# A change to a kernel

A Trainium2 kernel in raw Bass. Each change is traced through the code before it is run; then its result is given, and at the end why.

## The inputs

From the reference program:

~~~python
D_MODEL = 1024
BATCH = 1
SEQ = 2048
DEPTH = 1
DEC_BATCH = 8
DEC_SEQ = 1
PAST_LEN = 512
PAGE_SIZE = 128
PLE_DIM = 256
LRU_WIDTH = 512
LRU_BLOCKS = 8
LRU_BLOCK = LRU_WIDTH // LRU_BLOCKS
CONV_WIDTH = 4
ATT_HEADS = 4
ATT_HD = 64
ATT_WIDTH = ATT_HEADS * 2 * ATT_HD
MIX_WIDTH = LRU_WIDTH + ATT_WIDTH
IN_WIDTH = 2 * LRU_WIDTH + 3 * ATT_WIDTH
SPLITS = (LRU_WIDTH, 2 * LRU_WIDTH, 2 * LRU_WIDTH + ATT_WIDTH, 2 * LRU_WIDTH + 2 * ATT_WIDTH)
ROT_DIM = ATT_HD // 4
ROPE_THETA = 500000.0
Q_BLOCK = 128
D_FF = -(-8 * D_MODEL // (3 * 256)) * 256
NEG_INF = -1e30
kernel_name = 'hymba_rglru_diffattn_decode_step'
~~~

The reference program's inputs, by name, type and shape:

~~~text
x_prompt: float32 [1, 2048, 1024]
x_sample: float32 [8, 1, 1024]
cache_k: float32 [1, 40, 128, 4, 128]
cache_v: float32 [1, 40, 128, 4, 128]
state_conv: float32 [1, 8, 3, 512]
state_h: float32 [1, 8, 512]
page_table: int32 [8, 4]
p_prompt: float32 [1, 1, 2048, 256]
p_sample: float32 [1, 8, 1, 256]
norm_pre_mix: float32 [1, 1024]
w_in: float32 [1, 1024, 2560]
conv_w: float32 [1, 4, 512]
conv_b: float32 [1, 512]
lru_w_a: float32 [1, 8, 64, 64]
lru_b_a: float32 [1, 8, 64]
lru_w_x: float32 [1, 8, 64, 64]
lru_b_x: float32 [1, 8, 64]
lru_L: float32 [1, 512]
lambda_q1: float32 [1, 64]
lambda_k1: float32 [1, 64]
lambda_q2: float32 [1, 64]
lambda_k2: float32 [1, 64]
subln_g: float32 [1, 128]
w_out: float32 [1, 1024, 1024]
norm_post_mix: float32 [1, 1024]
norm_pre_ffn: float32 [1, 1024]
ffn_w_gate: float32 [1, 1024, 2816]
ffn_w_up: float32 [1, 1024, 2816]
ffn_w_down: float32 [1, 2816, 1024]
norm_post_ffn: float32 [1, 1024]
ple_w_gate: float32 [1, 1024, 1024]
ple_w_proj: float32 [1, 256, 1024]
ple_norm: float32 [1, 1024]
~~~

## The kernel

This version passes the check below. Parts that the changes do not touch are left out, as marked.

~~~python
from contextlib import ExitStack
import numpy as np
import concourse.bass as bass
from concourse import mybir
F32 = mybir.dt.float32
F32R = mybir.dt.float32r
I32 = mybir.dt.int32
ALU = mybir.AluOpType
ACT = mybir.ActivationFunctionType
AX = mybir.AxisListType.X
P = 128
D = 1024
SEQ = 2048
GROUP = 512
GROUPS = SEQ // GROUP
TILES = GROUP // P
NS = 8
WIDE = GROUP + NS
KD = D // P
LRU = 512
LC = LRU // P
# ... lines 22 to 38 left out
    def __init__(self, eng, sem, base=0):
        self.eng, self.sem, self.base, self.n = eng, sem, base, 0
# ... lines 41 to 51 left out
def project(nc, io, split, pool_turn):
    ctx = ExitStack()
    sb = lambda name, shape, dt=F32: ctx.enter_context(nc.sbuf_tensor(name, shape, dt))
    sem = lambda name: nc.alloc_semaphore(name=name)
    CH = 10
    SLOTS = 4
    RAW = 2
    AHEAD = 2
# ... lines 60 to 62 left out
    Q, K, V = range(3)
    ROWS, STAGES = 4, 3
# ... lines 65 to 67 left out
    ORDER = [(Q, 0), (Q, 1), (Q, 2), (Q, 3), (K, 0), (V, 0), (K, 1), (V, 1), (K, 2), (V, 2), (K, 3), (V, 3)]
    def staged(i, which, t):
        return 12 * i + ORDER.index((which, t))
# ... lines 71 to 77 left out
        i, which, t = USES[n - ROWS]
# ... lines 79 to 82 left out
    with ctx:
        ident = sb("a_ident", [P, P])
# ... lines 85 to 117 left out
        rows = sb("a_rows", [P, ROWS, 512])
# ... lines 119 to 125 left out
        s_ri = sb("a_s_ri", [P, 2, LC, NS])
        banks = [ctx.enter_context(nc.psum_tensor(f"a_bank{n}", [P, 512], F32)) for n in range(8)]
# ... lines 128 to 133 stand in the diff
        consts_in = sem("a_consts_in")
        ready0 = sem("a_memsets")
        eps_ready = sem("a_eps_ready")
# ... lines 137 to 142 stand in the diff
        hn_ready = sem("a_hn_ready")
        tp_done = sem("a_transposed")
        hi_ready = sem("a_hT_hi")
        lo_ready = sem("a_hT_ready")
# ... lines 147 to 156 left out
        gate_free = sem("a_gate_free")
# ... lines 158 to 162 left out
        rows_out = [sem(f"a_rows_out{n}") for n in range(ROWS)]
        qk_turned = sem("a_qk_transposed")
        stage_hi = sem("a_stage_hi")
        stage_lo = sem("a_stage_lo")
# ... lines 167 to 180 left out
        x_v = io["x_prompt"].rearrange("b (g t p) d -> (b g) t p d", g=GROUPS, p=P)
# ... lines 182 to 199 left out
        def _(sp):
            def load_x(i, pair):
                sp.dma_start(x[:, 2 * pair:2 * pair + 2], x_v[i, 2 * pair:2 * pair + 2].rearrange("t p d -> p t d")).then_inc(x_in[pair], 16)
            def load_w(n):
                c = n % CH
# ... lines 205 to 211 stand in the diff
            for c in range(AHEAD):
                load_w(c)
# ... lines 214 to 228 left out
            for i in range(GROUPS):
                last = i == GROUPS - 1
                if last:
                    sp.wait_ge(hn_ready, 4 * i + 1)
                    sp.dma_start(x[0:NS, 0], io["x_sample"].rearrange("b s d -> (b s) d")).then_inc(x_in[0], 16)
# ... lines 234 to 319 left out
        def _(act):
            link = Chain(act, act_chain)
            def split_in(n):
                act.wait_ge(raw_in[n % RAW], 16 * (n // RAW + 1))
                if n >= SLOTS:
                    chunk_used(act, n - SLOTS)
                nc.scalar.activation(w[:, n % SLOTS, 0], raw[:, n % RAW], ACT.Copy).then_inc(w_hi, 1)
# ... lines 327 to 336 left out
            def gates(i, g):
# ... lines 338 to 340 left out
                nc.scalar.activation(ri[:, 0], GB[0][:], ACT.Tanh, bias=half_b[:, 0, g:g + 1], scale=0.5).then_inc(gate_free, 1)
                nc.scalar.activation(ri[:, 1], GB[1][:], ACT.Tanh, bias=half_b[:, 1, g:g + 1], scale=0.5).then_inc(gate_free, 1)
                act.wait_ge(gate_free, 2 * (LC * i + g + 1))
                nc.scalar.activation(u[:], ri[:, 0], ACT.Tanh, bias=half_sp[:, g:g + 1], scale=half_sp[:, g:g + 1])
# ... lines 345 to 357 stand in the diff
                col, n = t * P, P if t < TILES else NS
                for half in range(2):
# ... lines 360 to 362 left out
                    nc.scalar.activation(hT[:, 0, 4 * half:4 * half + 4, col:col + n],
                                         TB[half][:, 0:4 * n].rearrange("p (k t) -> p k t", k=4), ACT.Copy).then_inc(hi_ready, 1)
# ... lines 365 to 380 left out
            def raw_rows(i, which, t):
# ... lines 382 to 388 left out
                else:
                    act.wait_ge(sjob_done, 8 + which + 1)
                    nc.scalar.activation(rows[0:NS, n % ROWS], SB_[0:NS], ACT.Copy).then_inc(sjob_free, 1)
            def stage_first(i, which, t):
                m = staged(i, which, t)
# ... lines 394 to 400 stand in the diff
            for n in range(AHEAD):
                split_in(n)
            act.wait_ge(ready0, 1)
            for pair in range(2):
                norm_stats(0, pair)
            for t in range(TILES):
                hi_halves(0, t)
# ... lines 408 to 413 stand in the diff
                    if c == 0 and last:
                        sample_stats()
                    if c == 1 and last:
                        act.wait_ge(states_turned, 1)
                        v = TB[0][:, 0:4 * LC * NS].rearrange("p (j c b) -> p c j b", j=4, b=NS)
# ... lines 419 to 427 left out
                    if c in (5, 7):
                        which = (c - 5) // 2
                        for t in range(TILES + (last and which == Q)):
                            raw_rows(i, which, t)
                    if c == 7 and last:
                        act.wait_ge(states_turned, 2)
# ... lines 434 to 452 stand in the diff
                        split_in(CH * (i + 1) + 1)
                    raw_rows(i, V, t)
                    stage_first(i, V, t)
# ... lines 456 to 468 left out
            nc.scalar.activation(x[0:NS, 0, LRU:2 * LRU], TB[0][0:NS], ACT.Copy).then_inc(states_out, 1)
            nc.scalar.activation(x[0:LC, 1, LRU:LRU + P], TB[1][0:LC, 0:P], ACT.Copy).then_inc(states_out, 1)
        @block.vector
        def _(dve):
# ... lines 473 to 496 left out
            def split_lo(n):
                dve.wait_ge(w_hi, n + 1)
                V_.tensor_tensor(w[:, n % SLOTS, 1], raw[:, n % RAW], w[:, n % SLOTS, 0].bitcast(F32), ALU.subtract).then_inc(w_ready, 1)
# ... lines 500 to 514 left out
            def normed(i, t):
                n = P if t < TILES else NS
                if t % 2 == 0:
                    pair = slice(t, t + 2) if t < TILES else slice(t, t + 1)
                    dve.wait_ge(std_ready, 2 * i + t // 2 + 1)
                    link(V_.reciprocal(rstd[0:n, pair], ssq[0:n, pair]))
                if t >= 2:
                    dve.wait_ge(tp_done, 8 * i + 2 * (t - 1))
                else:
                    wait_if_any(dve, tp_done, 8 * i)
                V_.scalar_tensor_tensor(hn[0:n, t % 2], x[0:n, t % TILES], rstd[0:n, t:t + 1], gain[0:n], ALU.mult, ALU.mult).then_inc(hn_ready, 1)
            def lo_halves(i, t):
                col, n = t * P, P if t < TILES else NS
                for half in range(2):
                    dve.wait_ge(hi_ready, 8 * i + 2 * t + half + 1)
                    dst = hT[:, :, 4 * half:4 * half + 4, col:col + n]
                    V_.tensor_tensor(dst[:, 1], TB[half][:, 0:4 * n].rearrange("p (k t) -> p k t", k=4),
                                     dst[:, 0].bitcast(F32), ALU.subtract).then_inc(lo_ready, 1)
# ... lines 533 to 557 left out
                link(V_.tensor_tensor(t2, rt[0:n, 2], rt[0:n, 3], ALU.add))
                V_.nop().then_inc(rows_ready, 1)
# ... lines 560 to 566 stand in the diff
                    V_.nop().then_inc(rows_ready, 1)
            def over(v):
# ... lines 569 to 605 left out
            normed(0, 1)
            for t in range(TILES):
                lo_halves(0, t)
                if t < 2:
                    normed(0, t + 2)
# ... lines 611 to 616 stand in the diff
                    if c == 0 and last:
                        normed(i, TILES)
# ... lines 619 to 624 left out
                    if c in (5, 7):
                        which = (c - 5) // 2
# ... lines 627 to 633 stand in the diff
                    if c in (2, 3, 4, 6):
# ... lines 635 to 644 stand in the diff
                        split_lo(CH * (i + 1) + 1)
                    stage_second(i, V, t)
# ... lines 647 to 657 left out
        def _(pe):
            pe.wait_ge(norm_in, 32)
            def products(out, blocks, lhs, rhs, first=True, end=True):
                for k in range(blocks):
                    for n, (a, b) in enumerate(PRODUCTS):
                        ins = nc.tensor.matmul(out, lhs(k, a), rhs(k, b), start=first and k == 0 and n == 0,
                                               stop=end and k == blocks - 1 and n == 2)
                return ins
            def turn_x(i, t):
                n = P if t < TILES else NS
                pe.wait_ge(hn_ready, 4 * i + t + 1)
                for half in range(2):
                    wait_if_any(pe, lo_ready, max(8 * i + 2 * t + half - 1, 0))
                    if i and t < TILES and half:
                        pe.wait_ge(stage_lo, staged(i - 1, K, min(t + 1, 3)) + 1)
                    for k in range(4):
                        kk = 4 * half + k
                        ins = nc.tensor.transpose(TB[half][:, k * n:k * n + n], hn[0:n, t % 2, kk * P:kk * P + P], ident[0:n, 0:n])
                    ins.then_inc(tp_done, 1)
# ... lines 677 to 691 stand in the diff
                if i == 0 and g == 0:
                    pe.wait_ge(consts_in, 16 * N_CONST)
# ... lines 694 to 696 left out
                wait_if_any(pe, gate_free, 2 * (LC * i + g))
                nc.tensor.matmul(GB[0][:], gate_w[:, 0, g], xc[:, g], start=True, stop=True)
                nc.tensor.matmul(GB[1][:], gate_w[:, 1, g], xc[:, g], start=True, stop=True).then_inc(gate_done, 1)
            def feature_job(i, j, cols):
                s, f = (CH * i + j // 2) % SLOTS, j % 2
                wv = w[:, s].rearrange("p a (k n) -> p a k n", n=256)
                if j < 4:
                    if i:
                        pe.wait_ge(stage_lo, staged(i - 1, V, j) + 1)
# ... lines 706 to 709 left out
            def sample_job(i, j):
                s, f = (CH * i + j // 2) % SLOTS, j % 2
                wv = w[:, s].rearrange("p a (k n) -> p a k n", n=256)
                if j:
                    pe.wait_ge(sjob_free, j)
                else:
                    pe.wait_ge(lo_ready, 8 * GROUPS + 2)
                    pe.wait_ge(gate_free, 2 * LC * i)
                products(SB_[:, 0:NS], KD, lambda k, a: wv[:, a, k, f * P:f * P + P],
                         lambda k, b: hT[:, b, k, GROUP:WIDE]).then_inc(sjob_done, 1)
            def token_half(i, which, kh, t):
                wv = w[:, (CH * i + 4 + 2 * which + kh) % SLOTS].rearrange("p a (k n) -> p a k n", n=512)
# ... lines 722 to 727 left out
                out = ACC[t][:] if t < TILES else SB_[0:n]
                ins = products(out, 4, lambda k, a: hT[:, a, 4 * kh + k, col:col + n],
                               lambda k, b: wv[:, b, k, :], kh == 0, kh == 1)
# ... lines 731 to 737 stand in the diff
                near, far = slice(0, 2 * P), slice(2 * P, GROUP)
                pe.wait_ge(w_ready, CH * i + 1)
# ... lines 740 to 745 stand in the diff
                if last:
                    turn_x(i, TILES)
                    for j in range(2):
                        sample_job(i, j)
                for c in range(1, 4):
                    pe.wait_ge(w_ready, CH * i + c + 1)
# ... lines 752 to 762 left out
                for c in range(4, 8):
                    which, kh = (c - 4) // 2, c % 2
                    pe.wait_ge(w_ready, CH * i + c + 1)
                    for t in range(TILES):
# ... lines 767 to 771 left out
                        if c == 7 and t == 1 and last:
                            pe.wait_ge(s_xc_ready, 1)
                            pe.wait_ge(xc_ready, LC * GROUPS)
                            pe.wait_ge(gate_free, 2 * LC * GROUPS)
                            pe.wait_ge(stage_lo, staged(i, Q, 3) + 1)
# ... lines 777 to 785 left out
                for c in (8, 9):
                    pe.wait_ge(w_ready, CH * i + c + 1)
                for t in range(TILES):
                    token_half(i, V, 0, t)
                    turn_rows(i, K, t)
# ... lines 791 to 798 stand in the diff
            pe.wait_ge(states_out, 1)
            GB = gate_banks(True)
# ... lines 801 to 807 left out
            nc.tensor.transpose(TB[1][0:LC, 0:P], hlast[:], ident[:]).then_inc(states_turned, 1)
def attend_first(nc, io, split, pool_turn, shared, early, cached):
# ... lines 810 to 819 left out
    sem = lambda name: nc.alloc_semaphore(name=name)
    ident, ident_r, mask, nlam, gain = shared
    STEPS = [(g, h, t, kc) for g in range(1) for h in range(HEADS) for t in range(TILES) for kc in range(g + 1)]
    NSTEP = len(STEPS)
    NT, NH = 4 * HEADS, HEADS
    tile_of = [16 * g + 4 * h + t for g, h, t, kc in STEPS]
    NK = [i // 16 + 1 for i in range(NT)]
    before = [sum(NK[:i]) for i in range(NT + 1)]
# ... lines 828 to 840 left out
    with ctx:
# ... lines 842 to 865 left out
        S = [ctx.enter_context(nc.psum_tensor(f"e_S{n}", [P, 2, 512], F32)) for n in range(2)]
# ... lines 867 to 903 left out
        def _(sp):
# ... lines 905 to 924 left out
            def load_entry(n):
# ... lines 926 to 928 left out
                src = mix_v[:, 2 * c:2 * c + 2, 0:GROUP] if kind == "m" else w_out[:, 2 * c:2 * c + 2, 0:512]
# ... lines 930 to 987 left out
        def _(act):
# ... lines 989 to 992 left out
            for t in range(END):
# ... lines 994 to 1037 left out
                if NSTEP < t <= NSTEP + 4:
                    n = t - NSTEP - 1
                    act.wait_ge(raw_in[n % 3], 16 * (n // 3 + 1))
                    src = raw[:, n % 3]
# ... lines 1042 to 1046 left out
        def _(dve):
# ... lines 1048 to 1050 left out
            for t in range(END):
# ... lines 1052 to 1109 left out
                if NSTEP < t <= NSTEP + 4:
                    n = t - NSTEP - 1
                    dve.wait_ge(split_hi, n + 1)
                    src = raw[:, n % 3]
# ... lines 1114 to 1172 left out
def feed(nc, io, split, sems, pool_turn, shared, early, cached):
    ctx = ExitStack()
    sem = lambda name: sems.enter_context(nc.semaphore(name))
    ident, ident_r, mask, nlam, sub_gain = shared
    w, raw, mixA, raw_in, split_hi, split_ready = early
    pages, qb, table, table_in, pages_in, qb_in, free = cached
    CH, SLOTS, RAW, AHEAD = 84, 4, 3, 2
# ... lines 1180 to 1186 stand in the diff
                found += [("gate", b), ("up", b)]
            pairs = (b1 - b0) // 2
            if part < 2:
# ... lines 1190 to 1196 stand in the diff
        return (24, 48, 68)[part] + (4, 4, 3)[part] * d + kp
    def chunks_of(item):
        kind = item[0]
        if kind == "mix0":
# ... lines 1201 to 1205 left out
        if kind in ("near", "far"):
            return [8, 9]
        if kind in ("gate", "up"):
            return [gate_chunk(item[1]) + (kind == "up")]
        if kind == "down":
# ... lines 1211 to 1220 stand in the diff
        for c in chunks_of(item):
            released[CH * i + c] = n + (i == LAST and item[0] == "gate")
    SPLITS = [[] for _ in range(len(ALL))]
    FIRST = [("m", 0, 0), ("m", 0, 1), ("w", 0), ("w", 1)]
    ready_c = 2
    for n, (i, item) in enumerate(ALL):
# ... lines 1227 to 1243 left out
    NT, NH = 48, 12
# ... lines 1245 to 1252 left out
    R, RH, W = NS * COMP, NS * HEADS, HEADS * P
# ... lines 1254 to 1278 left out
    ORDER = (2, 3, 0, 1)
# ... lines 1280 to 1284 left out
    def add_job(bank, *key):
        counts[bank] += 1
        job[key] = (bank, counts[bank])
    for n, (i, item) in enumerate(ALL):
        kind = item[0]
# ... lines 1290 to 1294 left out
        if kind in ("near", "far"):
# ... lines 1296 to 1312 left out
        if kind == "proj":
            for t in range(TILES):
                add_job(t % 2, i, "proj", item[1], t)
                if t % 2:
                    for half in range(2):
                        add_job(2 + half, i, "x2T", 2 * item[1] + t // 2, half)
# ... lines 1319 to 1324 stand in the diff
            size = int(np.prod(shape[1:])) * (2 if dt == mybir.dt.bfloat16 else 4)
            if offset is None:
# ... lines 1327 to 1329 left out
        R1 = sb("c_hT", [P, KD, 2, GROUP], F32R)
# ... lines 1331 to 1335 left out
        rows = sb("c_rows", [P, TILES, D])
# ... lines 1337 to 1345 left out
        s_hT = sb("c_s_hT", [P, KD, LO + NS], F32R)
# ... lines 1347 to 1381 left out
        pair = sb("d_pair", [R, RH])
# ... lines 1383 to 1403 left out
        B = [ctx.enter_context(nc.psum_tensor(f"c_bank{n}", [P, 512], F32)) for n in range(4)]
        S = ctx.enter_context(nc.psum_tensor("b_S", [P, 2, 512], F32))
# ... lines 1406 to 1429 left out
        v_ready = sem("c_v_ready")
# ... lines 1431 to 1493 left out
        x_v = io["x_prompt"].rearrange("b (g t p) d -> (b g) t p d", g=GROUPS, p=P)
# ... lines 1495 to 1506 left out
        def tiles(i):
            return range(TILES + 1) if i == LAST else range(TILES)
        def size_of(t):
            return P if t < TILES else NS
        def nth(i, t):
            return TILES * i + (t if i < LAST else (0 if t == TILES else t + 1)) + 1
        def turns(i, *found):
            return [t for t in found if t < TILES or i == LAST]
# ... lines 1515 to 1520 left out
        def wait_used(eng, c):
            i, item = ALL[released[c]]
            kind = item[0]
            if kind == "mix0":
                key = (i, "mix", 0, TILES - 1) if item[1] == 3 else None
            elif kind == "mix1":
                key = None
            elif kind == "mix1t":
                key = (i, "mix", 1, TILES - 1)
            elif kind == "far":
                key = (i, "up", 0)
            elif kind in ("gate", "up"):
                key = (i, kind, item[1])
            elif kind == "down":
                key = (i, "down", item[1], item[2], ORDER[-1]) if item[3] == (4, 4, 3)[item[1]] - 1 else None
            elif kind == "downt":
# ... lines 1537 to 1542 stand in the diff
                bank, n = job[key]
                eng.wait_ge(acc_done[bank], n)
            else:
                eng.wait_ge(w_used, PLAIN.index(released[c]) + 1)
        PLAIN = [n for n, (i, item) in enumerate(ALL) if item[0] == "mix1" or (item[0] == "mix0" and item[1] < 3) or
                 (item[0] == "down" and item[3] < (4, 4, 3)[item[1]] - 1) or (item[0] == "pg" and item[2] < 3)]
        def wait_done(eng, *key):
            bank, n = job[key]
            eng.wait_ge(acc_done[bank], n)
        def wait_bank(eng, *key):
# ... lines 1553 to 1558 left out
        def _(sp):
            def load_entry(e):
# ... lines 1561 to 1563 left out
                if e[0] == "w":
                    src = source(e[1] % CH)
                else:
                    if e[1] and e[2] >= 2:
                        sp.wait_ge(stored, 16 * 4 * e[1])
                    src = mix_v[:, 2 * e[2]:2 * e[2] + 2, e[1] * GROUP:e[1] * GROUP + GROUP]
# ... lines 1570 to 1726 left out
        def _(act):
# ... lines 1728 to 1760 left out
            def hi_halves(i, name, t):
                for half in range(2):
                    wait_done(act, i, name, t, half)
                    bank = job[i, name, t, half][0]
                    A.activation(R1[:, 4 * half:4 * half + 4, 0, t * P:t * P + P], B[bank][:].rearrange("p (k t) -> p k t", k=4), ACT.Copy).then_inc(t_hi, 1)
            def s_hi(dst, src):
                A.activation(dst[:, :, 0:NS], src.rearrange("p (k t) -> p k t", t=NS), ACT.Copy).then_inc(st_hi, 1)
            def gate_value(i, d, t):
                q = 2 * TILES * i + len(tiles(i)) * d + nth(i, t) - TILES * i
                wait_if_any(act, v_ready, max(q - 2, 0))
                if t < TILES:
                    wait_done(act, i, "pg", d, t)
                    A.activation(act1[:, q % 2], B[t][:], ACT.Tanh, scale=0.5).then_inc(sig_ready, 1)
                else:
# ... lines 1775 to 1781 stand in the diff
                last = i == LAST
                kind = item[0]
                j, was = ALL[n - 1] if n else (0, ("none",))
# ... lines 1785 to 1792 left out
                if was[0] in ("up", "far"):
# ... lines 1794 to 1796 left out
                    A.activation(act1[:, b % 2], B[UP_BANK(b) - 1][:], ACT.Tanh, scale=0.5).then_inc(silu_done, 1)
# ... lines 1798 to 1801 left out
                if was[0] == "down" and was[1] == 0 and was[3] == 3:
                    act.wait_ge(x1_out, 16 * (TILES * j + TILES))
                    for t in ORDER:
                        copy_out(j, ("down", 0, was[2], t), rows[:, t, was[2] * 512:was[2] * 512 + 512])
                if was == ("pg", 0, 3):
                    for t in turns(j, TILES, 0, 1, 2, 3):
                        gate_value(j, 0, t)
# ... lines 1809 to 1814 stand in the diff
                        mixed_norm(i, t)
                    if item[1] >= 2:
                        for t in turns(i, TILES, 0) if item[1] == 2 else (1,):
                            act.wait_ge(x1_ready, nth(i, t))
                            norm(1, t, row(t))
                if kind == "near":
# ... lines 1821 to 1824 left out
                    act.wait_ge(x1_ready, nth(i, 2))
                    norm(1, 2, row(2))
                if kind == "downt" and item[1]:
                    for t in turns(i, TILES, 0) if item[1] == 1 else (item[1] - 1,):
                        act.wait_ge(fo_ready, nth(i, t))
                        norm(2, t, frow(t))
                if item == ("proj", 0):
                    act.wait_ge(fo_ready, nth(i, 3))
# ... lines 1833 to 1835 left out
                if kind == "near":
                    act.wait_ge(x1_ready, nth(i, 3))
# ... lines 1838 to 1909 left out
                if last and kind == "down" and item[2] == 0 and item[3] < 2:
# ... lines 1911 to 1913 left out
                        act.wait_ge(sf_turned, b1 - 1)
                        s_hi(s_fT[:, b0:b1 - 1], ST[:, 0:(b1 - 1 - b0) * NS])
# ... lines 1916 to 1928 stand in the diff
            link = Chain(dve, dve_chain)
            V.memset(s_hT[:].bitcast(F32), 0.0)
# ... lines 1931 to 1945 left out
            def scaled(i, k, t, src, dst):
                n = size_of(t)
                dve.wait_ge(std[k], nth(i, t))
# ... lines 1949 to 1951 left out
            def residual(i, k, t, src, dst, ready):
                link(scaled(i, k, t, src, src))
                if t < TILES:
                    dve.wait_ge(xr_in[t % 2], 16 * (4 * i + k + t // 2 + 1))
                    V.tensor_tensor(dst, src, xr[:, t % 2], ALU.add).then_inc(ready, 1)
# ... lines 1957 to 1961 left out
            def normed(i, t):
                if t == TILES:
                    scaled(i, 1, t, s_row[:], s_hn[:]).then_inc(hn_ready, 1)
                    return
                if t >= 2:
                    wait_done(dve, i, "hnT", t - 2, 1)
                scaled(i, 1, t, rows[:, t], hn[:, t % 2]).then_inc(hn_ready, 1)
# ... lines 1969 to 2001 left out
            def gated(i, d, t):
                n = size_of(t)
                q = 2 * TILES * i + len(tiles(i)) * d + nth(i, t) - TILES * i
                if t == TILES:
                    s_take(S_ROWS("pg", 0, d), s_gate[:])
                dve.wait_ge(sig_ready, q)
                part = prow(t)[:, d * 512:d * 512 + 512]
                V.scalar_tensor_tensor(part, act1[0:n, q % 2], 1.0, part, ALU.add, ALU.mult).then_inc(v_ready, 1)
                dve.wait_ge(v_ready, q)
                if t < TILES:
                    V.nop().then_inc(acc_free[t], 1)
            def finish(i, t):
                link(scaled(i, 3, t, prow(t), prow(t)))
                V.tensor_tensor(frow(t), prow(t), frow(t), ALU.add).then_inc(y_ready, 1)
            for n, (i, item) in enumerate(ALL):
                last = i == LAST
                kind = item[0]
                j, was = ALL[n - 1] if n else (0, ("none",))
# ... lines 2020 to 2025 left out
                if was[0] in ("up", "far"):
# ... lines 2027 to 2036 left out
                    V.scalar_tensor_tensor(f, f, 1.0, B[bank][:], ALU.add, ALU.mult).then_inc(acc_free[bank], 1)
                    dve.wait_ge(acc_free[bank], count)
                    V.scalar_tensor_tensor(f, f, 0.5, B[bank + 1][:], ALU.mult, ALU.mult).then_inc(acc_free[bank + 1], 1)
# ... lines 2040 to 2043 left out
                if was[0] == "down" and was[1] and was[3] == (4, 4, 3)[was[1]] - 1:
                    for t in ORDER + (TILES,) * last:
                        add_rows(j, was[1], was[2], t)
                if was == ("pg", 0, 3):
                    for t in turns(j, TILES, 0, 1, 2, 3):
                        gated(j, 0, t)
# ... lines 2050 to 2055 stand in the diff
                    for t in turns(i, TILES, 0) if item[1] == 1 else (item[1] - 1,):
                        residual(i, 0, t, row(t), row(t), x1_ready)
                    if item[1] >= 2:
                        for t in turns(i, TILES, 0) if item[1] == 2 else (1,):
                            normed(i, t)
# ... lines 2061 to 2201 left out
                if last and kind == "down" and item[2] == 0 and item[3] < 2:
                    b0, b1 = PARTS[item[1]]
                    if item[3] == 0:
# ... lines 2205 to 2217 stand in the diff
            def products(out, blocks, lhs, rhs, first=True, end=True):
                for k in range(blocks):
                    for n, (a, b) in enumerate(PRODUCTS):
                        ins = T.matmul(out, lhs(k, a), rhs(k, b), start=first and k == 0 and n == 0,
                                       stop=end and k == blocks - 1 and n == 2)
                return ins
# ... lines 2224 to 2230 left out
            def weights(i, c, k):
                pe.wait_ge(split_ready, entry["w", CH * i + c] + 1)
                return w[:, (CH * i + c) % SLOTS].rearrange("p a (k n) -> p a k n", k=k)
            def finished_job(ins, *key):
                ins.then_inc(acc_done[job[key][0]], 1)
# ... lines 2236 to 2260 left out
            def sample_rows(name, x, d, split_name, blocks, lhs, rhs, first, end):
                n = S_ROWS(name, x, d)
                if first:
                    pe.wait_ge(so_free, n - 1) if n > 1 else pe.wait_ge(o_ready, NT)
                pe.wait_ge(st_lo, S_SPLIT[split_name])
                ins = sample_products(SO, blocks, lhs, rhs, first, end)
                if end:
                    ins.then_inc(so_done, 1)
            def sample_features(i, b):
# ... lines 2270 to 2277 left out
                wv = w[:, first:first + 2].rearrange("p a r (k n) -> p a r k n", k=KD)
                sample_products(S[:, b % 2, 0:2 * P].rearrange("p (a n) -> p a n", a=2), KD, lambda k: s_hT[:, k],
                                lambda k, r: wv[:, :, r, k]).then_inc(sg_done, 1)
            def work(i, item):
                last, kind = i == LAST, item[0]
                if kind in ("mix0", "mix1"):
                    d, kp = (0, item[1]) if kind == "mix0" else (1, 0)
                    wv = weights(i, 4 * d + kp, 2)
                    pe.wait_ge(split_ready, entry["m", i, kp] + 1)
                    src = operands(i, kp)
# ... lines 2288 to 2299 left out
                if kind == "mix1t":
                    t = item[1]
                    if last and t == 0:
                        for kp in range(1, 4):
                            wv = weights(i, 4 + kp, 2)
                            sample_rows("mix", 0, 1, "mix", 2, lambda k: s_hT[:, 2 * kp + k], lambda k, r: wv[:, r, k], False, kp == 3)
                    for kp in range(1, 4):
                        wv = weights(i, 4 + kp, 2)
                        src = operands(i, kp)
# ... lines 2309 to 2312 left out
                if kind in ("near", "far"):
                    pair = (0, 1) if kind == "near" else (2, 3)
# ... lines 2315 to 2324 left out
                    for which in range(2):
                        wv = weights(i, 8 + which, 8)
                        key = (i, ("gate", "up")[which], 0)
# ... lines 2328 to 2335 left out
                if kind in ("gate", "up"):
# ... lines 2337 to 2352 left out
                    wv = weights(i, gate_chunk(b) + which, 8)
# ... lines 2354 to 2361 left out
                if kind == "down":
# ... lines 2363 to 2367 left out
                    wv = weights(i, down_chunk(part, d, kp), 2)
# ... lines 2369 to 2382 left out
                if kind == "downt":
                    t = item[1]
                    wait_bank(pe, i, "down", 2, 1, t)
                    for kp in range(3):
                        wv = weights(i, 71 + kp, 2)
# ... lines 2388 to 2393 left out
                if kind == "proj":
                    d = item[1]
                    wv = weights(i, 74 + d, 2)
                    for t in range(TILES):
# ... lines 2398 to 2401 left out
                        wait_bank(pe, i, "proj", d, t)
                        ins = products(B[t % 2][:], 2, lambda k, a: pT[:, k, a, t * P:t * P + P], lambda k, r: wv[:, r, k])
                        finished_job(ins, i, "proj", d, t)
                        if t % 2:
                            x = 2 * d + t // 2
                            if x == 2 and last:
                                pe.wait_ge(x2_ready, nth(i, TILES))
                                pe.wait_ge(st_lo, S_SPLIT["f2b"])
                                turn_sample(s_fo)
                            pe.wait_ge(x2_ready, nth(i, x))
# ... lines 2412 to 2414 left out
                if kind == "pg":
                    d, kp = item[1:]
                    wv = weights(i, 76 + 4 * d + kp, 2)
                    for t in range(TILES):
# ... lines 2419 to 2422 left out
                        if d == 0 and kp == 0:
                            wait_lo(i, "x2T", t)
                        if kp == 0:
                            wait_bank(pe, i, "pg", d, t)
                        ins = products(B[t][:], 2, lambda k, a: R1[:, 2 * kp + k, a, t * P:t * P + P], lambda k, r: wv[:, r, k], kp == 0, kp == 3)
                        if kp == 3:
# ... lines 2429 to 2434 stand in the diff
                if x is not None and x % 4 == 3:
# ... lines 2436 to 2446 left out
                if n == SOFT + 2:
# ... lines 2448 to 2450 left out
                    T.matmul(PT[0:RH, 2 * P:2 * P + 1], pair[:], st[:, 6:7], start=True, stop=True).then_inc(from_pe, 1)
# ... lines 2452 to 2459 left out
                if n == FINISH + 2:
                    pe.wait_ge(to_pe, 3)
                    T.transpose(PT[:, 0:RH], os_[:], ident[0:RH, 0:RH]).then_inc(from_pe, 1)
# ... lines 2463 to 2507 left out
def build(nc, io):
    with ExitStack() as sems:
# ... lines 2510 to 2514 left out
        with nc.sbuf_tensor("ident", [P, P], F32) as ident, nc.sbuf_tensor("ident_r", [P, P], F32R) as ident_r, \
                nc.sbuf_tensor("mask_r", [P, P], F32R) as mask, nc.sbuf_tensor("nlam", [P, 1], F32) as nlam, \
                nc.sbuf_tensor("sub_gain", [P, 1], F32) as sub_gain:
# ... lines 2518 to 2548 left out
def _constants():
# ... lines 2550 to 2552 left out
    key, query = np.arange(P)[None, :], np.arange(P)[:, None]
# ... lines 2554 to 2575 left out
~~~

## The check

Each version is built for the chip and then run in the instruction-level simulator with its race detector on. The run must end, and the outputs must be finite and agree with the reference within bounds. A version can fail by a data race, a semaphore race, a deadlock, NaN or inf, wrong values, a read of memory that it has not written, or a refusal by the build. The simulator fills memory that was never written with NaN and refuses most reads of bytes that still belong to an earlier tile.

## Change 1, to the kernel above

~~~diff
--- before.py
+++ after.py
@@ -128,6 +128,8 @@
         TB = banks[0:2]
         ACC = banks[2:6]
         SB_ = banks[6]
+        def turn_bank(which, t):
+            return TB[1] if which == K else TB[(t + 1) % 2]
         def gate_banks(last):
             return (banks[7], banks[0]) if last else (banks[7], banks[6])
         norm_in = sem("a_norm_consts_in")
@@ -137,6 +139,7 @@
         sp_chain_a = sem("a_softplus_act")
         sp_ready = sem("a_softplus_ready")
         x_in = [sem(f"a_x_in{n}") for n in range(2)]
+        x_first = [sem(f"a_x_first{n}") for n in range(2)]
         act_chain = sem("a_act_chain")
         dve_chain = sem("a_dve_chain")
         std_ready = sem("a_std_ready")
@@ -205,7 +208,8 @@
                 if n >= RAW:
                     sp.wait_ge(w_ready, n - RAW + 1)
                 sp.dma_start(raw[:, n % RAW].rearrange("p (k n) -> p k n", n=width(c)), chunk(c)).then_inc(raw_in[n % RAW], 16)
-            load_x(0, 0)
+            for t in range(2):
+                sp.dma_start(x[:, t], x_v[0, t]).then_inc(x_first[t], 16)
             sp.dma_start(gain[:], io["norm_pre_mix"].broadcast_to([P, D])).then_inc(norm_in, 16)
             sp.dma_start(ident[:], io["ident"]).then_inc(norm_in, 16)
             load_x(0, 1)
@@ -345,13 +349,16 @@
                 wait_if_any(act, lru_done, LC * i + max(g - 1, 0))
                 nc.scalar.activation(aa[:, g % 2], ri[:, 0], ACT.Exp, bias=neg_half_sp[:, g:g + 1], scale=neg_half_sp[:, g:g + 1]).then_inc(tanh_ready, 1)
             def norm_stats(i, pair):
-                act.wait_ge(x_in[pair], 16 * (i + 1))
+                if i or pair:
+                    act.wait_ge(x_in[pair], 16 * (i + pair))
                 wait_if_any(act, hn_ready, 4 * i)
                 for t in (2 * pair, 2 * pair + 1):
+                    if i == 0 and pair == 0:
+                        act.wait_ge(x_first[t], 16)
                     link(nc.scalar.activation(junk[:], x[:, t], ACT.Square, accum_out=ssq[:, t:t + 1]))
                 nc.scalar.activation(ssq[:, 2 * pair:2 * pair + 2], ssq[:, 2 * pair:2 * pair + 2], ACT.Sqrt, bias=eps[:], scale=1.0 / D).then_inc(std_ready, 1)
             def sample_stats():
-                act.wait_ge(x_in[0], 16 * (GROUPS + 1))
+                act.wait_ge(x_in[0], 16 * GROUPS)
                 link(nc.scalar.activation(junk[0:NS], x[0:NS, 0], ACT.Square, accum_out=ssq[0:NS, TILES:]))
                 nc.scalar.activation(ssq[0:NS, TILES:], ssq[0:NS, TILES:], ACT.Sqrt, bias=eps[0:NS], scale=1.0 / D).then_inc(std_ready, 1)
             def hi_halves(i, t):
@@ -394,7 +401,7 @@
                 wait_if_any(act, stage_out[m % STAGES], 16 * (m // STAGES))
                 if which < V:
                     act.wait_ge(qk_turned, turned(i, which, t))
-                    src = TB[1]
+                    src = turn_bank(which, t)
                 else:
                     src = ACC[t]
                 nc.scalar.activation(stage[:, m % STAGES, :, 0], src[:].rearrange("p (h e) -> p h e", h=HEADS), ACT.Copy).then_inc(stage_hi, 1)
@@ -408,6 +415,8 @@
             for i in range(GROUPS):
                 last = i == GROUPS - 1
                 for c in range(8):
+                    if c == 6:
+                        stage_first(i, Q, 0)
                     split_in(CH * i + c + AHEAD)
                     if c == 0 and i == 0:
                         softplus()
@@ -434,19 +443,19 @@
                         nc.scalar.activation(x[0:NS, 0, 0:LRU], TB[0][0:NS], ACT.Copy).then_inc(states_out, 1)
                         nc.scalar.activation(x[0:3, 1, 0:LRU], TB[1][0:3], ACT.Copy).then_inc(states_out, 1)
                     if c == 6:
-                        for t in range(TILES):
+                        for t in range(1, TILES):
                             stage_first(i, Q, t)
                     if c in (3, 4, 5, 7):
                         root(i, min(c - 3, 3))
                     if c == 7 and not last:
-                        for pair in range(2):
-                            norm_stats(i + 1, pair)
+                        norm_stats(i + 1, 0)
                     if 2 <= c < 6:
                         gates(i, c - 2)
-                if not last:
-                    split_in(CH * (i + 1))
                 for t in range(TILES):
                     stage_first(i, K, t)
+                    if t == 0 and not last:
+                        norm_stats(i + 1, 1)
+                        split_in(CH * (i + 1))
                     if t == 0 and last:
                         raw_rows(i, K, TILES)
                     if t == 3 and not last:
@@ -560,7 +569,7 @@
             def stage_second(i, which, t):
                 m = staged(i, which, t)
                 dve.wait_ge(stage_hi, m + 1)
-                src = TB[1] if which < V else ACC[t]
+                src = turn_bank(which, t) if which < V else ACC[t]
                 V_.tensor_tensor(stage[:, m % STAGES, :, 1], src[:].rearrange("p (h e) -> p h e", h=HEADS),
                                  stage[:, m % STAGES, :, 0].bitcast(F32), ALU.subtract).then_inc(stage_lo, 1)
                 if which == V:
@@ -611,6 +620,8 @@
             for i in range(GROUPS):
                 last = i == GROUPS - 1
                 for c in range(8):
+                    if c == 6:
+                        stage_second(i, Q, 0)
                     split_lo(CH * i + c + AHEAD)
                     if c == 0 and i == 0:
                         softplus()
@@ -627,7 +638,7 @@
                         for t in range(TILES + (last and which == Q)):
                             rotate(i, which, t)
                     if c == 6:
-                        for t in range(TILES):
+                        for t in range(1, TILES):
                             stage_second(i, Q, t)
                     if c in (3, 4, 5, 7):
                         lru_tail(i, min(c - 3, 3))
@@ -635,10 +646,11 @@
                         lru_head(i, min(c - 2, 3))
                 if not last:
                     normed(i + 1, 0)
-                    normed(i + 1, 1)
-                    split_lo(CH * (i + 1))
                 for t in range(TILES):
                     stage_second(i, K, t)
+                    if t == 0 and not last:
+                        normed(i + 1, 1)
+                        split_lo(CH * (i + 1))
                     if t == 0 and last:
                         rotate(i, K, TILES)
                     if t == 3 and not last:
@@ -677,15 +689,16 @@
             def turn_rows(i, which, t):
                 n = USE[i, which, t]
                 pe.wait_ge(rows_ready, n + 1)
-                if which or t:
-                    before = (which, t - 1) if t else (Q, 3)
-                    pe.wait_ge(stage_lo, staged(i, *before) + 1)
+                if which == K:
+                    pe.wait_ge(stage_lo, staged(i, *((K, t - 1) if t else (Q, 3))) + 1)
+                elif t >= 2:
+                    pe.wait_ge(stage_lo, staged(i, Q, t - 2) + 1)
                     if which == K and t >= 2 and i < GROUPS - 1:
                         pe.wait_ge(lo_ready, 8 * (i + 1) + 2 * (t - 1))
                 if i == GROUPS - 1 and (which, t) == (K, 0):
                     pe.wait_ge(states_out, 2)
                 for h in range(HEADS):
-                    ins = nc.tensor.transpose(TB[1][:, h * P:h * P + P], rows[:, n % ROWS, h * P:h * P + P], ident[:])
+                    ins = nc.tensor.transpose(turn_bank(which, t)[:, h * P:h * P + P], rows[:, n % ROWS, h * P:h * P + P], ident[:])
                 ins.then_inc(qk_turned, 1)
             def gate(i, g):
                 GB = gate_banks(i == GROUPS - 1)
@@ -731,7 +744,7 @@
                 if kh == 1:
                     ins.then_inc(job_done if t < TILES else sjob_done, 1)
                 return ins
-            for t in range(TILES):
+            for t in range(3):
                 turn_x(0, t)
             for i in range(GROUPS):
                 last = i == GROUPS - 1
@@ -740,6 +753,8 @@
                 pe.wait_ge(lo_ready, 8 * i + 4)
                 for j in range(2):
                     feature_job(i, j, near)
+                    if j == 0:
+                        turn_x(i, 3)
                 pe.wait_ge(lo_ready, 8 * i + 8)
                 for j in range(2):
                     feature_job(i, j, far).then_inc(job_done, 1)
@@ -791,8 +806,6 @@
                     token_half(i, V, 1, t)
                     if t and not last:
                         turn_x(i + 1, t - 1)
-                if not last:
-                    turn_x(i + 1, 3)
             for kh in range(2):
                 token_half(GROUPS - 1, V, kh, TILES)
             pe.wait_ge(s_xc_ready, 1)
@@ -1180,7 +1193,8 @@
     PARTS = ((0, 8), (8, 16), (16, FB))
     LO = 32
     LAST = GROUPS - 1
-    def group_items():
+    BY_TILE = tuple(range(GROUPS))
+    def group_items(i):
         found = [("mix0", kp) for kp in range(4)] + [("mix1", 0)] + [("mix1t", t) for t in range(TILES)] + [("near", 0), ("far", 0)]
         for part, (b0, b1) in enumerate(PARTS):
             for b in range(max(b0, 1), b1):
@@ -1190,7 +1204,8 @@
                 found += [("down", part, d, kp) for d in range(2) for kp in range(pairs)]
             else:
                 found += [("down", 2, 0, kp) for kp in range(pairs)] + [("downt", t) for t in range(TILES)]
-        return found + [("proj", d) for d in range(2)] + [("pg", d, kp) for d in range(2) for kp in range(4)]
+        found += [("proj", d) for d in range(2)] + [("pg", 0, kp) for kp in range(4)] + [("pg", 1, 0)]
+        return found + ([("pgt", t) for t in range(TILES)] if i in BY_TILE else [("pg", 1, kp) for kp in range(1, 4)])
     def gate_chunk(b):
         return 8 + 2 * b + (0, 8, 16)[b // 8]
     def down_chunk(part, d, kp):
@@ -1211,10 +1226,10 @@
             return [down_chunk(*item[1:])]
         if kind == "downt":
             return [71, 72, 73]
+        if kind == "pgt":
+            return [81, 82, 83]
         return [74 + item[1]] if kind == "proj" else [76 + 4 * item[1] + item[2]]
-    GI = group_items()
-    PER = len(GI)
-    ALL = [(i, item) for i in range(GROUPS) for item in GI]
+    ALL = [(i, item) for i in range(GROUPS) for item in group_items(i)]
     at = {key: n for n, key in enumerate(ALL)}
     released = {}
     for n, (i, item) in enumerate(ALL):
@@ -1319,6 +1334,8 @@
         if kind == "pg" and item[2] == 3:
             for t in range(TILES):
                 add_job(t, i, "pg", item[1], t)
+        if kind == "pgt":
+            add_job(item[1], i, "pg", 1, item[1])
     with ctx:
         top = [nc.sbuf_base + -nc.sbuf_base % 64]
         def sb(name, shape, dt=F32, offset=None):
@@ -1537,6 +1554,8 @@
                 key = (i, "down", 2, 1, TILES - 1)
             elif kind == "proj":
                 key = (i, "proj", item[1], TILES - 1)
+            elif kind == "pgt":
+                key = (i, "pg", 1, TILES - 1)
             else:
                 key = (i, "pg", item[1], TILES - 1) if item[2] == 3 else None
             if key:
@@ -1775,7 +1794,10 @@
                     act.wait_ge(so_free, S_ROWS("pg", 0, d))
                     A.activation(act1[0:NS, q % 2], s_gate[:], ACT.Tanh, scale=0.5).then_inc(sig_ready, 1)
             def gate_norm(i, t):
-                act.wait_ge(v_ready, 2 * TILES * i + 2 * len(tiles(i)))
+                if i in BY_TILE:
+                    act.wait_ge(v_ready, 2 * TILES * i + len(tiles(i)) + nth(i, t) - TILES * i)
+                else:
+                    act.wait_ge(v_ready, 2 * TILES * i + 2 * len(tiles(i)))
                 norm(3, t, prow(t))
             act.wait_ge(eps_set, 1)
             for n, (i, item) in enumerate(ALL):
@@ -1809,6 +1831,13 @@
                 if was == ("pg", 1, 3):
                     for t in range(TILES):
                         gate_value(j, 1, t)
+                if was == ("pgt", 3):
+                    gate_value(j, 1, 3)
+                    gate_norm(j, 3)
+                if kind == "pgt" and item[1]:
+                    for t in turns(i, TILES, 0) if item[1] == 1 else (item[1] - 1,):
+                        gate_value(i, 1, t)
+                        gate_norm(i, t)
                 if kind == "mix1t" and item[1]:
                     for t in turns(i, TILES, 0) if item[1] == 1 else (item[1] - 1,):
                         copy_half(i, 1, t)
@@ -1916,13 +1945,11 @@
                     else:
                         act.wait_ge(sf_turned, b1)
                         s_hi(s_fT[:, b1 - 1:b1], ST[:, (b1 - 1 - b0) * NS:(b1 - b0) * NS])
-                if i and item in (("mix0", 0), ("mix0", 1)):
+                if i and i - 1 not in BY_TILE and item in (("mix0", 0), ("mix0", 1)):
                     for t in (2 * item[1], 2 * item[1] + 1):
                         gate_norm(i - 1, t)
-            for t in turns(LAST, TILES, 0, 1, 2, 3):
-                gate_value(LAST, 1, t)
-            for t in turns(LAST, TILES, 0, 1, 2, 3):
-                gate_norm(LAST, t)
+            gate_value(LAST, 1, 3)
+            gate_norm(LAST, 3)
         @block.vector
         def _(dve):
             V = nc.vector
@@ -2050,6 +2077,13 @@
                 if was == ("pg", 1, 3):
                     for t in range(TILES):
                         gated(j, 1, t)
+                if was == ("pgt", 3):
+                    gated(j, 1, 3)
+                    finish(j, 3)
+                if kind == "pgt" and item[1]:
+                    for t in turns(i, TILES, 0) if item[1] == 1 else (item[1] - 1,):
+                        gated(i, 1, t)
+                        finish(i, t)
                 if kind == "mix1t" and item[1]:
                     if last and item[1] == 1:
                         s_take(S_ROWS("mix", 0, 1), s_row[:, 512:])
@@ -2205,13 +2239,11 @@
                         s_lo(f"f{item[1]}a", s_fT[:, b0:b1 - 1], ST[:, 0:(b1 - 1 - b0) * NS])
                     else:
                         s_lo(f"f{item[1]}b", s_fT[:, b1 - 1:b1], ST[:, (b1 - 1 - b0) * NS:(b1 - b0) * NS])
-                if i and item in (("mix0", 0), ("mix0", 1)):
+                if i and i - 1 not in BY_TILE and item in (("mix0", 0), ("mix0", 1)):
                     for t in (2 * item[1], 2 * item[1] + 1):
                         finish(i - 1, t)
-            for t in turns(LAST, TILES, 0, 1, 2, 3):
-                gated(LAST, 1, t)
-            for t in turns(LAST, TILES, 0, 1, 2, 3):
-                finish(LAST, t)
+            gated(LAST, 1, 3)
+            finish(LAST, 3)
         @block.tensor
         def _(pe):
             T = nc.tensor
@@ -2429,6 +2461,18 @@
                             finished_job(ins, i, "pg", d, t)
                     if kp < 3:
                         ins.then_inc(w_used, 1)
+                if kind == "pgt":
+                    t = item[1]
+                    if last and t == 0:
+                        for kp in range(1, 4):
+                            wv = weights(i, 80 + kp, 2)
+                            sample_rows("pg", 0, 1, "x2T", 2, lambda k: s_hT[:, 2 * kp + k], lambda k, r: wv[:, r, k], False, kp == 3)
+                    for kp in range(1, 4):
+                        wv = weights(i, 80 + kp, 2)
+                        ins = products(B[t][:], 2, lambda k, a: R1[:, 2 * kp + k, a, t * P:t * P + P], lambda k, r: wv[:, r, k], False, kp == 3)
+                        if kp == 2:
+                            yield
+                    finished_job(ins, i, "pg", 1, t)
             heads_turned = turned_steps = 0
             for n, (i, item) in enumerate(ALL):
                 x = finished(n, 2)
~~~

### Trace

1. The hunks, in order.
- `turn_bank`: Q tiles go to `TB[(t + 1) % 2]` (Q0 and Q2 in `TB[1]`, Q1 and Q3 in `TB[0]`), K stays in `TB[1]`.
- `x_first[2]` added; the first pair of x arrives as two DMAs; thresholds on `x_in` in `norm_stats` and `sample_stats` change.
- `stage_first` and `stage_second` read `turn_bank`; (Q, 0) moves before the split at c == 6.
- `norm_stats(i+1, 1)`, `normed(i+1, 1)` and the first split of the next group move after the staging of (K, 0).
- `turn_rows`: its waits on `stage_lo` and `lo_ready` are rewritten; its output is `turn_bank`.
- PE: `turn_x(i, 3)` moves between near feature jobs 0 and 1; the tail call goes.
- `feed`: `group_items(i)`, new item `pgt`, chunks 81 to 83 released by it, jobs on banks 0 to 3, per-tile `gate_value`, `gate_norm`, `gated`, `finish`, and `PER` removed.

2. `x_in` counts. Pair 0 is now loaded through `x_in[0]` only for groups 1 to 3, then the sample. For i = 1 the wait is 16 * 1; for i = 3 it is 48; the sample wait is 16 * 4 = 64, which is 3 + 1 loads. Pair 1 keeps 16 * (i + 1). In group 0 `act.wait_ge(x_first[t], 16)` covers each tile before its Square. DVE reads x in `normed` only after `std_ready`. This closes.

3. Moved norm work. `norm_stats(i+1, 1)` runs after `stage_first(i, K, 0)`. `normed(i+1, 1)` has t % 2 = 1, so it needs only the pair-0 reciprocal. `normed(i+1, 2)` waits for `std_ready` 2(i+1) + 2, which the moved call supplies. PE reaches `turn_rows(i, K, 0)` with a wait on staging of (Q, 3), not on `hn_ready` 4(i+1) + 2, so this move makes no cycle.

4. `turn_x(i, 3)` moved. Its waits are `hn_ready` 4i + 4, `lo_ready` 8i + 5 then 8i + 6, and `stage_lo` of (i-1, K, 3). `normed(i, 3)` needs `tp_done` 8i + 4, given by tiles 0 and 1. `lo_ready` 8i + 6 needs the halves of tile 2, turned before. The far jobs wait for 8i + 8 after the call. No cycle shows in the printed lines.

5. `turn_rows`, conditions by hand. The new text is
`if which == K: pe.wait_ge(stage_lo, ...)`, then `elif t >= 2: pe.wait_ge(stage_lo, staged(i, Q, t - 2) + 1)`, and inside that elif stands the unchanged
`if which == K and t >= 2 and i < GROUPS - 1: pe.wait_ge(lo_ready, 8 * (i + 1) + 2 * (t - 1))`.
In the elif `which` is Q, so the inner test can never be true. For K the `lo_ready` wait is gone. Before, at i = 0, K2 waited for 10 and K3 for 12. Is that order supplied elsewhere?

6. PE order at the end of group 0: `token_half(V,0,1)`, `turn_rows(K,1)`, `token_half(V,1,1)`, `turn_x(1,0)`, `token_half(V,0,2)`, `turn_rows(K,2)`. `turn_x(1,0)` with half = 1 writes `TB[1]`, having waited for `lo_ready` 8 and `stage_lo` of (0, K, 1). Then `turn_rows(0,K,2)` writes `TB[1]` again. Its waits are `rows_ready` for (K, 2) and `stage_lo` `staged(0,K,1)` + 1 = 6 + 1 = 7.
- The `stage_lo` value 7 was already demanded by `turn_x(1,0)`, half 1, so it adds nothing.
- `rows_ready` for (K, 2) comes from `rotate(i, K, t)` in the c == 7 pass, ahead of all staging of K on DVE. It says nothing about `lo_halves(1, 0)`.

7. The readers of that half are `hi_halves(1, 0)` on ACT, `TB[half][:, 0:4 * n]`, and `lo_halves(1, 0)` on DVE, which raises `lo_ready` from 9 to 10. Both depend on `tp_done` from `turn_x(1,0)`, so both start after the transposes. No printed semaphore from either is waited on before `turn_rows(0,K,2)`. Lines 722 to 727, the start of `token_half`, are left out; its job needs the ACC bank and old hT columns, and the explicit `lo_ready` wait was placed in `turn_rows` for exactly this reuse. The token_half matmuls in between only give time: they order PE against itself, not against ACT and DVE.

8. Could the DVE queue order help? `stage_lo` 7 fires at `stage_second(0,K,1)`. `lo_halves(1,0)` needs `turn_x(1,0)` half 1, and that needs the same value 7, so the lo halves always come after the increment being waited on. The wait can therefore never cover the read. The following wait, K3 on (K, 2), is the same: `turn_x(1,1)` half 1 asks for `staged(0,K,2)` + 1, and K3 asks for that same number. The middle groups 1 and 2 repeat this; group 3 has no `turn_x` for a next group.

9. Consequence. `TB[1]` is one bank and both accesses span its columns on 128 partitions. The Trainium skill's PSUM page says a TensorE write beside a ScalarE or VectorE access of one bank and quadrant is an error and asks for semaphore guarding by bank. Here the transpose of rows may also replace normalised x before it is copied, so values could suffer too, but the unordered pair is the first event.

10. Q ping-pong. Q2 waits for staging of Q0 (`TB[1]`), Q3 for Q1 (`TB[0]`), and K0 for Q3, which covers all earlier Q staging. In the last group `TB[0]` is also banks[0], the second gate bank. Q1 there has only `rows_ready`, while ACT runs `raw_rows` for Q at c == 5 before `gates(i, 3)`. Whether PE waits for `gate_free` in between depends on omitted lines 767 to 771, so this is left open as a possible second conflict.

11. `pgt`. `("pg", 1, 0)` starts the four banks and keeps its `w_used` in `PLAIN`; `pgt` t accumulates kp 1 to 3 with first False and finishes on kp 3, one `acc_done` per bank as `add_job` counts. `gate_norm` for group 0, tile 0 waits for `v_ready` 0 + 4 + 1 = 5, which is `gated(0,1,0)`. For LAST, the sample has nth 13, giving 24 + 5 + 13 - 12 = 30, equal to its q. `finish` follows std[3] in the same tile order. The last calls handle tile 3 only, the others being done at items 1 to 3. `R1` is unchanged until the next group's mix operands are split into it, which waits for the `pg` jobs. Nothing here fails in the printed lines. Uses of the removed `PER` in omitted lines cannot be seen.

12. Weighing. The lost `lo_ready` wait at (K, 2) of group 0 leaves a PE write of `TB[1]` unordered with ACT and DVE reads, on every schedule, and it is met before anything in `feed`. The gate bank in the last group is later and only possible. No cycle was found that would stop the run. The forecast is a data race on the PSUM bank `TB[1]`, reported by the detector.

Verdict before the run: it fails with a data race (chance of passing: 4 in 100).

### Result

The version failed with a data race.

~~~text
PsumBankConflict: PSUM bank conflict (core 0): Activation READ(a_bank1) and the earlier PE WRITE(a_bank1) both use PSUM bank 1, partitions 0-31, and nothing orders them: the earlier instruction is PE instruction #568 and engine Activation is only synchronized with PE instructions through #552.
Prior Instruction I-3216 :  PE Matmult out=[dt.float32@a_bank1_set+384:[[512, 128], [1, 128]]] in=[dt.float32@a_ident_set:[[128, 128], [1, 128]], dt.float32@a_rows_set+1408:[[2048, 128], [1, 128]]] start_tensor_calc=True stop_tensor_calc=True is_transpose=True tile_size=(128, 128) tile_position=(0, 0)  update:S[a_qk_transposed]++1
Current Instruction I-679 : ACT Activation wait:S[a_transposed]>=10 out=[dt.float32r@a_hT_set+2080:[[8320, 128], [520, 4], [1, 128]]] in=[dt.float32@a_bank1_set:[[512, 128], [1, 512]], 0, 1, 0] func=ActivationFunctionType.Copy  update:S[a_hT_hi]++1
~~~

## Trying a fix

Steps 5 to 8 found this fault. PE #568, reading rows slot 2 (1408 = 2 * 512 + 384), is head 3 of `turn_rows(0, K, 2)`; Activation I-679, waiting for `a_transposed` 10, is `hi_halves(1, 0)`, half 1. The K branch needs its `lo_ready` wait. Step 10's `TB[0]` reuse likely needs the last `gate_free`.

~~~diff
--- before.py
+++ after.py
@@ -692,8 +692,10 @@
                 if which == K:
                     pe.wait_ge(stage_lo, staged(i, *((K, t - 1) if t else (Q, 3))) + 1)
+                    if t >= 2 and i < GROUPS - 1:
+                        pe.wait_ge(lo_ready, 8 * (i + 1) + 2 * (t - 1))
                 elif t >= 2:
                     pe.wait_ge(stage_lo, staged(i, Q, t - 2) + 1)
-                    if which == K and t >= 2 and i < GROUPS - 1:
-                        pe.wait_ge(lo_ready, 8 * (i + 1) + 2 * (t - 1))
+                if i == GROUPS - 1 and (which, t) == (Q, 1):
+                    pe.wait_ge(gate_free, 2 * LC * GROUPS)
                 if i == GROUPS - 1 and (which, t) == (K, 0):
                     pe.wait_ge(states_out, 2)
~~~

K2 and K3 again wait for `lo_ready` 8(i+1)+2 and 8(i+1)+4, which order both readers of `TB[1]` before the transposes. Q1 of the last group waits for `gate_free` 32, after the last Tanh reads of bank 0. That wait deadlocks only if PE issues the last gate, or the sample's Q rows, after Q1; Q2 already depends on them through ACT order. Omitted lines and `feed`, which has not run yet, hold the remaining risk. Chance of passing: 72 in 100.

The patched version passed the check.

The pass confirms the K-branch wait: before K2 and K3, PE again waits for both readers of `TB[1]`. It cures the fault, though no chip ran it. The `gate_free` wait for Q1 rests on a guess at left-out lines and no run tested it alone, so its need is not proven. The Q ping-pong and the moved work stay.

## Why change 1 failed

The rule comes from the Trainium skill's PSUM page: a TensorE write and a ScalarE or VectorE access of one bank and quadrant must be ordered by a semaphore. Before the change, the `lo_ready` test was reached for K2 and K3 and supplied that order.

A chip could be harmed too: if the accesses overlap they raise `PSUM_COLLISION`, and a late ACT or DVE would read turned rows in place of normalised x (not run).

The trace in hindsight. Steps 5 to 8 decided it and hold: the dead inner test, `lo_ready` 10 lost at K2, and `stage_lo` 7 already spent. Step 10 left the `TB[0]` gate-bank conflict open on left-out lines. The message does not settle it. The patched version waits for `gate_free` 32 before Q1 of the last group, so it does not have that conflict, but its pass does not show that the wait was needed. The pass also answers the doubt about removed `PER` and the `pgt` counts as far as the simulator goes.

To carry over. When a wait chain is rewritten with `if`/`elif`, evaluate each nested condition under its new parent, and for each wait thus lost find whether a remaining one can fire only after the last reader of the reused PSUM bank.
